# A change to a kernel

A Trainium2 kernel in raw Bass. Each change is traced through the code before it is run; then its result is given, and at the end why.

## The inputs

From the reference program:

~~~python
D_MODEL = 1024
BATCH = 1
SEQ = 2048
DEPTH = 1
N_MIXERS = 2
NORM_EPS = 1e-6
GLA_HEADS = 4
GLA_DK = D_MODEL // 2
GLA_DV = D_MODEL
GLA_DK_HEAD = GLA_DK // GLA_HEADS
GLA_DV_HEAD = GLA_DV // GLA_HEADS
GLA_RANK = 16
GLA_TAU = 16.0
GLA_CHUNK = 64
GLA_IN = 2 * GLA_DK + GLA_DV + GLA_RANK + GLA_DV
DSW_HEADS = 16
DSW_HEAD_DIM = D_MODEL // DSW_HEADS
DSW_WIDTH = DSW_HEADS * DSW_HEAD_DIM
DSW_GROUPS = ((128, 1), (512, 4), (2048, 16))
N_GROUPS = len(DSW_GROUPS)
DSW_IN = N_GROUPS * 3 * DSW_WIDTH + DSW_WIDTH
REL_BUCKETS = 32
REL_MAX_DIST = 2048
CTX_LEN = 256
GRID_W = 64
D_MIX = D_MODEL
D_ATTN = D_MIX // 2
D_CONV = D_MIX - D_ATTN
HEAD_DIM = 64
N_Q_HEADS = D_ATTN // HEAD_DIM
N_KV_HEADS = 2
GROUP = N_Q_HEADS // N_KV_HEADS
ROPE_AXIS_DIM = HEAD_DIM // 2
ROPE_THETA = 10000.0
Q_BLOCK = 128
CONV_WIDTH = 31
CONV_PAD = (CONV_WIDTH - 1) // 2
EPS = 1e-6
Q_LO, Q_HI = 0, D_ATTN
K_LO, K_HI = Q_HI, Q_HI + N_KV_HEADS * HEAD_DIM
D_IN = ZC_HI
def setup_inputs(seed=0):
    out = dict(first_inputs(seed))
    for name, value in second_inputs(seed + 1).items():
        if name != "x":
            out[name + "_2"] = value
    return out
def setup_inputs(seed=0):
    import zlib
    import numpy as np
    out = dict(_drawn_inputs(seed))
    spreads = {}
    factors = {'ctx_2': 8.0,
     'b_mod_2': 4.063,
     'norm_w_2': 3.521,
     'q_norm_w_2': 8.0,
     'k_norm_w_2': 8.0,
     'conv_b_2': 8.0,
     'conv_ln_w_2': 4.416,
     'conv_ln_b_2': 8.0,
     'b_pw_2': 8.0}
    for name, (base, spread) in spreads.items():
        noise = np.random.default_rng([zlib.crc32(name.encode()), seed]).standard_normal(out[name].shape)
        drawn = base * np.exp(spread * noise) if base else spread * noise
        out[name] = __import__('jax').numpy.asarray(drawn.astype(out[name].dtype))
    for name, factor in factors.items():
        out[name] = (out[name] * factor).astype(out[name].dtype)
    return out
~~~

## The kernel

This version passes the check below. Parts that the changes do not touch are left out, as marked.

~~~python
from contextlib import ExitStack
import numpy as np
import concourse.bass as bass
from concourse import mybir
F32 = mybir.dt.float32
F32R = mybir.dt.float32r
U32 = mybir.dt.uint32
ALU = mybir.AluOpType
ACT = mybir.ActivationFunctionType
AX_X = mybir.AxisListType.X
ds = bass.ds
P = 128
SEQ, D = 2048, 1024
KT = D // P
TB = 512
NB = SEQ // TB
NT = TB // P
EPS = 1e-6
UP = 1
GLA_H, GLA_DK, GLA_DV, RANK, CHUNK = 4, 128, 256, 16, 64
# ... lines 21 to 27 left out
GROUPS, GROUP_GAP = 4, 32
# ... lines 29 to 54 left out
def modulation(nc, d, keep):
    with ExitStack() as ctx:
# ... lines 57 to 86 left out
        with nc.Block() as block:
            @block.sync
            def _(sp):
# ... lines 90 to 100 left out
                for name, src in (("sel", "sel"), ("reset", "reset"), ("w_alpha", "gla_w_alpha")):
                    sp.dma_start(keep[name][:], d[src]).then_inc(keep["consts"], 16)
            @block.scalar
            def _(act):
# ... lines 105 to 124 left out
                for n in range(NS):
                    act.wait_ge(slab_used, UP + n + 1)
                    for g in range(GROUPS if n < NS - 1 else GROUPS // 2):
                        part = slice(GROUP_GAP * g, GROUP_GAP * g + 1)
                        act.activation(rows[part, WC * n:WC * (n + 1)], bank[n % 2][part, :], ACT.Copy).then_inc(row_copied, 1)
# ... lines 130 to 175 left out
            def _(dve):
                dve.memset(vrows[:], 0.0).then_inc(rows_clear, 1)
                dve.wait_ge(cols_made, UP + 1)
                dve.tensor_copy(cols[:], ps_cols[:]).then_inc(cols_copied, 1)
                dve.wait_ge(tanh_made, UP + 1)
                dve.wait_ge(cols_copied, UP + 1)
                dve.scalar_tensor_tensor(csil[:], ctan[:], 1.0, cols[:, 0:24], ALU.add, ALU.mult).then_inc(mod_step, 1)
                dve.wait_ge(mod_step, UP + 1)
                dve.tensor_scalar(csil[:], csil[:], 0.5, None, ALU.mult).then_inc(silu_made, 1)
                dve.tensor_scalar(keep["half_gn"][:], col("gla_norm_g"), 0.5, None, ALU.mult).then_inc(mod_step, 1)
                for c in range(1, KT):
                    dve.wait_ge(x_squared, UP + c + 1)
                    if c > 1:
                        dve.wait_ge(x_added, UP + c - 1)
                    dve.tensor_tensor(total[:], square[:, 0, :] if c == 1 else total[:], square[:, c % 2, :], ALU.add).then_inc(x_added, 1)
                dve.wait_ge(x_summed, UP + 1)
                dve.tensor_scalar(mean[:], ps_sum[:], 1.0 / D, EPS, ALU.mult, ALU.add).then_inc(x_mean, 1)
                dve.wait_ge(x_rs0, UP + 1)
                newton_rsqrt(dve, root[:], mean[:], step_t[:], x_step, 0)
                dve.wait_ge(x_step, UP + 4)
                for c in range(KT):
                    dve.tensor_tensor(xr[:, c, :], xr[:, c, :], root[:], ALU.mult).then_inc(x_normed, 1)
                dve.wait_ge(slab_used, UP + NS)
                for g in range(GROUPS // 2, GROUPS):
                    part = slice(GROUP_GAP * g, GROUP_GAP * g + 1)
                    dve.tensor_copy(rows[part, WC * (NS - 1):WC * NS], bank[(NS - 1) % 2][part, :]).then_inc(last_copied, 1)
                dve.wait_ge(mods_made, UP + 1)
                dve.tensor_tensor(modv[:, 0, :], ps_mod[:], col("ada_b"), ALU.add).then_inc(mod_step, 1)
                dve.wait_ge(mod_step, UP + 3)
                dve.scalar_tensor_tensor(gains[:, 0, :], modv[:, 0, 8:16], 1.0, col("norm_g"), ALU.add, ALU.mult).then_inc(mod_step, 1)
                dve.wait_ge(mod_step, UP + 4)
                def rest_h(c):
                    dve.wait_ge(h_hi, UP + c + 1)
                    dve.scalar_tensor_tensor(a_lo[:, c, :], xr[:, c, :], modv[:, 0, c:c + 1], a_hi[:, c, :].bitcast(F32), ALU.add, ALU.subtract
                                             ).then_inc(h_lo, 1)
                for c in range(KT):
                    dve.wait_ge(x_normed, UP + c + 1)
                    dve.tensor_scalar(xr[:, c, :], xr[:, c, :], gains[:, 0, c:c + 1], None, ALU.mult).then_inc(x_scaled, 1)
                    if c >= 2:
                        rest_h(c - 2)
                rest_h(KT - 2)
                rest_h(KT - 1)
                dve.wait_ge(h_lo, UP + KT)
def newton_rsqrt(dve, y, v, t, step, n):
    dve.tensor_tensor(t, v, y, ALU.mult).then_inc(step, 1)
    dve.wait_ge(step, UP + n + 1)
    dve.scalar_tensor_tensor(t, t, -0.5, y, ALU.mult, ALU.mult).then_inc(step, 1)
    dve.wait_ge(step, UP + n + 2)
    dve.scalar_tensor_tensor(y, t, 1.5, y, ALU.add, ALU.mult).then_inc(step, 2)
SMALL_STEPS = 14
def small_rsqrt(dve, y, v, t, step, n):
    dve.tensor_scalar(t.bitcast(U32), v.bitcast(U32), 1, None, ALU.logical_shift_right).then_inc(step, 1)
    dve.wait_ge(step, UP + n + 1)
    dve.tensor_scalar(y.bitcast(U32), t.bitcast(U32), -1.0, float(0x5f3759df), ALU.mult, ALU.add).then_inc(step, 1)
    for i in range(3):
        dve.wait_ge(step, UP + n + 2 + 4 * i)
        newton_rsqrt(dve, y, v, t, step, n + 2 + 4 * i)
def gla_block(nc, d, keep):
    NPROJ = 24
# ... lines 235 to 240 stand in the diff
        n = len(LATER_AT) * (b - 1) + LATER_AT.index(j)
        return n if n < len(IN2_COLS) else None
    with ExitStack() as ctx:
        sb, ps, sem = pools(nc, ctx, "gla")
        cols, modv, gains, ident = keep["cols"], keep["modv"], keep["gains"], keep["ident"]
        def col(name):
            at, n = VROWS[name]
            return cols[:, at:at + n]
        a_hi, a_lo = keep["a_hi"], keep["a_lo"]
        xr = keep["xr"]
        o_t = keep["x1"]
        xrc = sb("xrc", [P, 2, TB])
        qk = sb("qk", [P, 2, GLA_H, TB])
        v_tok = sb("v_tok", [P, NT, D])
        zb = sb("zb", [P, GLA_H, TB])
        eb = sb("eb", [P, GLA_H, TB])
        tmp = sb("tmp", [P, 6, TB])
        w_raw = keep["w_raw"]
        w_hi, w_lo = keep["w_hi"][0:3], keep["w_lo"][0:3]
        w2_hi, w2_lo = keep["w_hi"][3], keep["w_lo"][3]
        glr_raw, w_alpha, sel, reset, ones = (keep[n] for n in ("glr_raw", "w_alpha", "sel", "reset", "ones"))
        glr_hi = sb("glr_hi", [P, KT, RANK], F32R)
        glr_lo = sb("glr_lo", [P, KT, RANK], F32R)
        glr_t = sb("glr_t", [RANK, TB])
        qe, qb, ke, kd, kdt, att = (sb(n, [P, GLA_H, P]) for n in ("qe", "qb", "ke", "kd", "kdt", "att"))
        dec = sb("dec", [P, GLA_H, 2])
        s_in = sb("s_in", [P, 2, GLA_H, GLA_DV])
        s_mid = sb("s_mid", [P, GLA_H, GLA_DV])
        on = sb("on", [P, D])
        ost = sb("ost", [P, 4, GLA_H])
        G = [ps(f"bank_g{i}", [P, TB]) for i in range(2)]
        T = [ps(f"bank_t{i}", [P, TB]) for i in range(2)]
        A = ps("bank_a", [P, TB])
        KV = ps("bank_kv", [P, TB])
        O = ps("bank_o", [P, 2, TB])
        def kv_at(h, c):
            return ((KV, T[1]), (A, T[0]))[h // 2][c][:, GLA_DV * (h % 2):GLA_DV * (h % 2 + 1)]
        scores_seen = sem("scores_seen")
        consts, glr_split, cleared = keep["consts"], sem("glr_split"), sem("cleared")
        x_sq, x_added, x_summed, x_mean, x_ln, x_rs0, x_step, x_scaled = (
            sem(n) for n in ("x_sq", "x_added", "x_summed", "x_mean", "x_ln", "x_rs0", "x_step", "x_scaled"))
        h_hi, h_lo = keep["h_hi"], keep["h_lo"]
        x_landed = [sem(f"x_landed{i}") for i in range(2)]
        xr_landed = [sem(f"xr_landed{i}") for i in range(2)]
        w_landed = keep["w_landed"]
        pair_landed = [sem(f"pair_landed{s}") for s in range(3)]
        w_kept = [sem(f"w_kept{s}") for s in range(3)]
        w2_rounded, w2_rest, w2_kept = sem("w2_rounded"), sem("w2_rest"), sem("w2_kept")
        w_rounded, w_rest, proj, proj_out = sem("w_rounded"), sem("w_rest"), sem("proj"), sem("proj_out")
        glr_done, glr_copied, z, zc, zstep, la, scan = (
            sem(n) for n in ("glr_done", "glr_copied", "z", "zc", "zstep", "la", "scan"))
        vt, v_copied = sem("vt"), sem("v_copied")
        dif, exps, qs_dve, qs_pool = sem("dif"), sem("exps"), sem("qs_dve"), sem("qs_pool")
        a_done, kd_done, kdt_copied, at_done = sem("a_done"), sem("kd_done"), sem("kdt_copied"), sem("at_done")
        kv, smid, snew, o_done = sem("kv"), sem("smid"), sem("snew"), sem("o_done")
        osq, oms, ors_step, on_done, ot, ot_copied = (
            sem(n) for n in ("osq", "oms", "ors_step", "on_done", "ot", "ot_copied"))
# ... lines 298 to 301 left out
        u_sq, u_added, u_sum, u_ms, u_ln, u_rs0, u_step, u_scaled, u_hi_made, u_lo_made, u_stored = (
            sem(n) for n in ("u_sq", "u_added", "u_sum", "u_ms", "u_ln", "u_rs0", "u_step", "u_scaled", "u_hi_made", "u_lo_made",
                             "u_stored"))
        u_mean, u_root = on[:, 0:TB], on[:, TB:2 * TB]
        u_early, pair_early = keep["u_early"], keep["pair_early"]
        WC = TB
        NS = 3 * D // WC
        csil, group_sum = keep["csil"], keep["group_sum"]
        wslab = (v_tok[:].rearrange("p t n -> p (t n)").rearrange("p (k n) -> p k n", k=KT), o_t)
        mod_row = [on[0:GROUP_ROWS, WC * i:WC * (i + 1)] for i in range(2)]
        mod_bank, mod_at = T[1], O[:, 0, 0:6 * KT].rearrange("p (j v) -> p j v", v=2)
        slab_landed = [sem(f"slab_landed{i}") for i in range(2)]
        rows_clear, slab_used, row_copied, row_turned, mod_step = (
            sem(n) for n in ("rows_clear", "slab_used", "row_copied", "row_turned", "mod_step"))
        w_in = d["gla_w_in"].rearrange("(k p) n -> p k n", p=P)
        w_out = d["gla_w_out"].rearrange("(k p) n -> p k n", p=P)
        x_t = d["x_t"].rearrange("(c p) t -> p c t", p=P)
        h1t = d["h1t"].rearrange("(c p) t -> p c t", p=P)
        u_of = {part: d[part].rearrange("(c p) t -> p c t", p=P) for part in ("u_hi", "u_lo")}
        def tok(t):
            return slice(P * t, P * (t + 1))
        nc.all_engine_barrier()
        with nc.Block() as block:
            @block.sync
            def _(sp):
                def load_raw(n):
                    g, col0 = n // 4, P * (n % 4)
                    src, at = (w_in, g * TB) if g < 4 else (w_in, g * TB + RANK) if g < 6 else (w_out, (g - 6) * TB)
                    if n >= 2:
                        sp.wait_ge(w_rest, UP + n - 1)
                    sp.dma_start(w_raw[n % 2][:], src[:, :, at + col0:at + col0 + P]).then_inc(w_landed[n % 2], 16)
                def keep_split(n):
                    sp.wait_ge(w_rest, UP + n + 1)
                    for part, tile in (("w1_hi", w_hi[n % 3]), ("w1_lo", w_lo[n % 3])):
                        sp.dma_start(d[part][n], tile[:].rearrange("p k n -> p (k n)").bitcast(F32)).then_inc(w_kept[n % 3], 16)
                def load_pair(n):
                    j = n % NW
                    sp.wait_ge(proj, UP + n - 2)
                    if n < NW + 3:
                        sp.wait_ge(w_kept[n % 3], UP + 32 * (n // 3))
                    if n < 2 * NW:
                        sp.wait_ge(w_kept[j % 3], UP + 32 * (j // 3 + 1))
                    for part, tile in (("w1_hi", w_hi[n % 3]), ("w1_lo", w_lo[n % 3])):
                        sp.dma_start(tile[:].rearrange("p k n -> p (k n)").bitcast(F32), d[part][j]).then_inc(pair_landed[n % 3], 16)
                w_in2 = d["w_in_2"].rearrange("(k p) n -> p k n", p=P)
                def load_later(m):
                    if m >= 2:
                        sp.wait_ge(w2_rest, UP + m - 1)
                    else:
                        sp.wait_ge(w_rest, UP + NW - 1 + m)
                    sp.dma_start(w_raw[m % 2][:], w_in2[:, :, IN2_COLS[m]:IN2_COLS[m] + P]).then_inc(w_landed[m % 2], 16)
                def keep_later(m):
                    sp.wait_ge(w2_rest, UP + m + 1)
                    for part, tile in (("w2_hi", w2_hi), ("w2_lo", w2_lo)):
                        sp.dma_start(d[part][m], tile[:].rearrange("p k n -> p (k n)").bitcast(F32)).then_inc(w2_kept, 16)
                def load(n):
                    if n < NW:
# ... lines 359 to 368 stand in the diff
                def load_early_u():
                    for half in range(2):
                        chunks = slice(4 * half, 4 * half + 4)
                        for part, dst in (("u_hi", a_hi), ("u_lo", a_lo)):
                            sp.dma_start(dst[:, chunks, :].bitcast(F32), u_of[part][:, chunks, 0:TB]).then_inc(u_early[half], 16)
                def store_h1(b):
                    sp.wait_ge(h1, UP + b * 8 + 8)
                    sp.dma_start(h1t[:, :, ds(b * TB, TB)], o_t[:]).then_inc(h1_stored, 16)
                for b in range(NB):
                    for j in range(NW):
                        if b == 0:
                            keep_split(j)
                        load(b * NW + j + 2)
                        if b == 0 and j == NW - 1:
                            load_later(0)
                        m = later_tile(b, j)
                        if m is not None and m + 1 < len(IN2_COLS):
                            load_later(m + 1)
                        m = later_tile(b, j - 2)
                        if m is not None:
                            keep_later(m)
                        c = j - 23
                        if 0 <= c < KT:
                            sp.wait_ge(x1, UP + b * 8 + max(c - 1, 0))
                            sp.dma_start(xrc[:, c % 2, :], x_t[:, c, b * TB:(b + 1) * TB]).then_inc(xr_landed[c % 2], 16)
                            if c in (1, 2) and b + 1 < NB:
                                half = slice(4 * (c - 1), 4 * c)
                                sp.wait_ge(y_lo, UP + b * 8 + 4 * c)
# ... lines 397 to 409 stand in the diff
                load_early_pair(0)
                sp.wait_ge(proj, UP + NB * NW)
                load_early_u()
                load_early_pair(1)
            @block.gpsimd
            def _(pool):
                pool.memset(att[:], 0.0).then_inc(cleared, 1)
                pool.memset(s_in[:, 0, :, :], 0.0).then_inc(cleared, 1)
                def later_rest(b, j):
                    m = later_tile(b, j)
                    if m is not None:
                        pool.wait_ge(w2_rounded, UP + m + 1)
                        pool.tensor_tensor(w2_lo[:], w_raw[m % 2][:], w2_hi[:].bitcast(F32), ALU.subtract).then_inc(w2_rest, 1)
                def ahead(n):
                    later_rest(n // NW, n % NW)
                    if n + 1 < NW:
                        pool.wait_ge(w_rounded, UP + n + 2)
                        pool.tensor_tensor(w_lo[(n + 1) % 3][:], w_raw[(n + 1) % 2][:], w_hi[(n + 1) % 3][:].bitcast(F32),
                                           ALU.subtract).then_inc(w_rest, 1)
                def decay_k(b, t):
                    u = b * PER + t
                    pool.wait_ge(exps, UP + u * 5 + 2)
                    pool.wait_ge(a_done, UP + u)
                    pool.tensor_tensor(ke[:], qk[:, 1, :, tok(t)], tmp[:, 1, :].rearrange("p (h i) -> p h i", h=4), ALU.mult).then_inc(qs_pool, 1)
                    pool.wait_ge(exps, UP + u * 5 + 4)
                    pool.wait_ge(kd_done, UP + u)
                    pool.tensor_tensor(kd[:], qk[:, 1, :, tok(t)], tmp[:, 3, :].rearrange("p (h i) -> p h i", h=4), ALU.mult).then_inc(qs_pool, 1)
                ahead(-1)
                for b in range(0, NB):
                    for g in range(0, 3):
                        for s in range(4):
                            ahead(b * NW + g * 4 + s)
                    for s in range(4):
                        ahead(b * NW + 12 + s)
                        if s == 2:
                            decay_k(b, 0)
                    for t in range(PER):
                        ahead(b * NW + 16 + 2 * t)
                        if t + 1 < PER:
                            decay_k(b, t + 1)
                        ahead(b * NW + 17 + 2 * t)
                    for g in range(0, 2):
                        for s in range(4):
                            ahead(b * NW + 24 + g * 4 + s)
            @block.tensor
            def _(pe):
                def gemm(group, s, banks=G, first_wait=None, between=None):
                    m = group * 4 + s
                    hi, lo = w_hi[m % 3], w_lo[m % 3]
                    if m < NW:
                        pe.wait_ge(w_rest, UP + m + 1)
                    else:
                        pe.wait_ge(pair_landed[m % 3], UP + 32 * (m // 3 - (NW - m % 3 + 2) // 3 + 1))
                    for k in range(KT):
                        if k == BETWEEN_AT and between is not None:
                            between()
                        if first_wait is not None:
# ... lines 467 to 608 left out
            def _(act):
# ... lines 610 to 657 left out
                def decays(b, t):
# ... lines 659 to 663 left out
                    for n, (src, scale) in enumerate(((eb[:, :, tok(0)], 1 / 16), (eb[:, :, tok(0)], -1 / 16),
                                                      (zb[:, :, tok(t)], 1 / 16), (eb[:, :, tok(1)], 1 / 16))):
                        act.activation(tmp[:, n, :].rearrange("p (h i) -> p h i", h=4), src, ACT.Exp, scale=scale).then_inc(exps, 1)
# ... lines 667 to 677 left out
                for b in range(0, NB):
# ... lines 679 to 684 left out
                                       scale=float(GLA_DK) ** -0.5 if j < 4 else 1.0).then_inc(proj_out, 1)
                        if b == 0 and 1 <= j < NS - 1:
                            act.wait_ge(slab_used, UP + j)
                            load_slab(j + 1)
                        if b:
                            if j == 0:
                                rsqrt_x1(b - 1)
                            if j in (1, 2):
                                for c in range(4 * (j - 1), 4 * j):
                                    square_h1(b - 1, c)
                            if j == 4:
                                root_of_h(b - 1)
                            if j in (5, 6):
                                for c in range(4 * (j - 5), 4 * (j - 4)):
                                    round_u(b - 1, c)
                    at0 = VROWS["gla_b_alpha"][0]
                    for h, bank in enumerate((O[:, 0, :], O[:, 1, :], A[:], KV[:])):
                        act.wait_ge(z, UP + b * 4 + h + 1)
                        act.activation(zb[:, h, :], bank, ACT.Identity, bias=cols[:, at0 + h:at0 + h + 1]).then_inc(zc, 1)
                    for j in range(8):
                        round_next(b * 8 + 2 + j // 4, j % 4)
                        if j == 6:
                            decays(b, 0)
                        if j >= 2:
                            act.wait_ge(vt, UP + b * 8 + j - 1)
                        act.wait_ge(proj, UP + b * NW + 8 + j + 1)
                        act.activation(tmp[:, 4 + j % 2, :], G[j % 2][:], ACT.Copy).then_inc(proj_out, 1)
                        if j == 0:
                            act.wait_ge(zc, UP + b * 4 + 4)
                            act.wait_ge(h1, UP + b * 8)
                            act.activation(eb[:], zb[:], ACT.Abs).then_inc(zstep, 1)
                        if j == 1:
                            act.wait_ge(zstep, UP + b * 3 + 1)
                            act.activation(eb[:], eb[:], ACT.Exp, scale=-1.0).then_inc(zstep, 1)
                        if j == 2:
                            act.wait_ge(zstep, UP + b * 3 + 2)
                            act.activation(eb[:], eb[:], ACT.Ln, bias=1.0).then_inc(zstep, 1)
                    def copy_kdt(t):
                        act.wait_ge(kd_done, UP + b * PER + t + 1)
                        act.activation(kdt[:].rearrange("p h i -> p (h i)"), KV[:], ACT.Copy).then_inc(kdt_copied, 1)
                    copy_kdt(0)
                    for t in range(PER):
                        u = b * PER + t
                        act.wait_ge(ot, UP + u * 2)
                        for h in range(GLA_H):
                            act.wait_ge(o_done, UP + u * 4 + 2 + h // 2 * 2)
                            act.activation(on[:, GLA_DV * h:GLA_DV * (h + 1)], O[:, h // 2, GLA_DV * (h % 2):GLA_DV * (h % 2 + 1)],
                                           ACT.Square, accum_out=ost[:, 0, h:h + 1]).then_inc(osq, 1)
                        round_next(b * 8 + 4 + t // 2, 2 * (t % 2))
                        act.wait_ge(ors_step, UP + u * SMALL_STEPS + SMALL_STEPS)
                        act.wait_ge(osq, UP + u * 4 + 4)
                        for h in range(GLA_H):
                            act.activation(on[:, GLA_DV * h:GLA_DV * (h + 1)], O[:, h // 2, GLA_DV * (h % 2):GLA_DV * (h % 2 + 1)],
                                           ACT.Copy, scale=ost[:, 2, h:h + 1]).then_inc(on_done, 1)
                        if t + 1 < PER:
                            decays(b, t + 1)
                        for i in range(2):
                            r = 2 * t + i
                            if i == 1:
                                round_next(b * 8 + 4 + t // 2, 2 * (t % 2) + 1)
                                act.wait_ge(u_stored, UP + b * 32)
                                for half in range(2):
                                    act.wait_ge(ot, UP + u * 2 + half + 1)
                                    act.activation(o_t[:, 4 * half:4 * half + 4, tok(t)], T[half][:].rearrange("p (c i) -> p c i", c=4),
                                                   ACT.Copy).then_inc(ot_copied, 1)
                                if t + 1 < PER:
                                    copy_kdt(t + 1)
                            act.wait_ge(proj, UP + b * NW + 16 + r + 1)
                            if r >= 2:
                                act.wait_ge(r_done, UP + b * 8 + r - 1)
                            act.activation(tmp[:, 4 + r % 2, :], G[r % 2][:], ACT.Tanh, scale=0.5).then_inc(tanh_r, 1)
                    act.wait_ge(proj, UP + b * NW + NPROJ)
                    for c in range(KT):
                        act.wait_ge(y_done, UP + b * 8 + c + 1)
                        act.activation(a_hi[:, c, :], xr[:, c, :], ACT.Copy).then_inc(y_hi, 1)
                    def square_x1(c):
                        act.wait_ge(x1, UP + b * 8 + c + 1)
                        if c >= 2:
                            act.wait_ge(sq_added, UP + b * (KT - 1) + max(c - 2, 1))
                        act.activation(tmp[:, c % 2, :], o_t[:, c, :], ACT.Square).then_inc(sq, 1)
                    for c in range(KT):
                        round_next(b * 8 + 6 + c // 4, c % 4)
                        if c and b + 1 < NB:
                            square_x1(c - 1)
                        if c in (3, 4) and b + 1 < NB:
                            squares_of_x(b + 1, c - 3)
                        if c == 5 and b + 1 < NB:
                            root_of_x(b + 1)
                    if b + 1 < NB:
                        for c in range(KT):
                            round_h(b + 1, c)
                        square_x1(KT - 1)
            @block.vector
            def _(dve):
                def add_squares_of_x(b, chunks):
                    for c in chunks:
                        dve.wait_ge(x_sq, UP + (b - 1) * 8 + c + 1)
                        if c == 1:
                            dve.wait_ge(exps, UP + b * PER * 5)
                        else:
                            dve.wait_ge(x_added, UP + (b - 1) * (KT - 1) + c - 1)
                        dve.tensor_tensor(eb[:, 2, :], tmp[:, 2, :] if c == 1 else eb[:, 2, :], tmp[:, 2 + c % 2, :], ALU.add).then_inc(x_added, 1)
                def mean_of_x(b):
                    dve.wait_ge(x_summed, UP + b)
                    dve.tensor_scalar(eb[:, 0, :], O[:, 1, :], 1.0 / D, EPS, ALU.mult, ALU.add).then_inc(x_mean, 1)
                def newton_of_x(b):
                    dve.wait_ge(x_rs0, UP + b)
                    newton_rsqrt(dve, eb[:, 1, :], eb[:, 0, :], eb[:, 2, :], x_step, (b - 1) * 4)
                    dve.wait_ge(x_step, UP + b * 4)
                def scale_x(b, chunks):
                    for c in chunks:
                        dve.scalar_tensor_tensor(xr[:, c, :], xr[:, c, :], gains[:, 0, c:c + 1], eb[:, 1, :], ALU.mult, ALU.mult).then_inc(x_scaled, 1)
                def split_h(b):
                    for c in range(KT):
                        dve.wait_ge(h_hi, UP + b * 8 + c + 1)
                        dve.scalar_tensor_tensor(a_lo[:, c, :], xr[:, c, :], modv[:, 0, c:c + 1], a_hi[:, c, :].bitcast(F32),
                                                 ALU.add, ALU.subtract).then_inc(h_lo, 1)
                def norm_x1(b):
                    dve.wait_ge(sqs, UP + b + 1)
                    dve.tensor_scalar(eb[:, 0, :], O[:, 0, :], 1.0 / D, EPS, ALU.mult, ALU.add).then_inc(tv, 1)
                    dve.wait_ge(trs0, UP + b + 1)
# ... lines 806 to 815 left out
                def split_u(b):
# ... lines 817 to 824 left out
                    def rest_of_u(c):
                        dve.wait_ge(u_hi_made, UP + b * 8 + c + 1)
                        dve.scalar_tensor_tensor(xr[:, c, :].bitcast(F32R), xr[:, c, :], modv[:, 1, c:c + 1], o_t[:, c, :],
                                                 ALU.add, ALU.subtract).then_inc(u_lo_made, 1)
# ... lines 829 to 855 left out
                def copy_row(n):
# ... lines 857 to 859 left out
                    for g in range(GROUPS):
                        part = slice(GROUP_GAP * g, GROUP_GAP * g + 2)
                        dve.tensor_copy(mod_row[n % 2][part, :], mod_bank[part, :]).then_inc(row_copied, 1)
# ... lines 863 to 870 left out
                dve.wait_ge(mod_step, UP + 4)
                for b in range(0, NB):
                    if b:
                        norm_x1(b - 1)
                        split_u(b - 1)
                    for j in range(8):
                        if j == 6:
                            decay_q(b, 0)
                        dve.wait_ge(vt, UP + b * 8 + j + 1)
                        dve.tensor_copy(v_tok[:, :, tok(j)], T[j % 2][:].rearrange("p (t i) -> p t i", t=NT)).then_inc(v_copied, 1)
                        if j == 2:
                            dve.wait_ge(zstep, UP + b * 3 + 3)
                            dve.scalar_tensor_tensor(eb[:], zb[:], 0.0, eb[:], ALU.min, ALU.subtract).then_inc(la, 1)
                            dve.wait_ge(la, UP + b + 1)
                        if j == 3:
                            for h in range(GLA_H):
                                dve.tensor_tensor_scan(zb[:, h, :], reset[:], eb[:, h, :], 0.0, ALU.mult, ALU.add).then_inc(scan, 1)
                        if j == 4:
                            dve.wait_ge(scan, UP + b * 4 + 4)
                            logdiffs(b, 0)
                    def mask_scores(t):
                        dve.wait_ge(cleared, UP + 2)
                        dve.wait_ge(a_done, UP + b * PER + t + 1)
                        dve.sem_inc(scores_seen, 1)
                        dve.copy_predicated(att[:], sel[:].rearrange("p (h i) -> p h i", h=1).broadcast_to([P, GLA_H, P]),
                                            A[:].rearrange("p (h i) -> p h i", h=4)).then_inc(at_done, 1)
                    def gate_y(c):
                        dve.scalar_tensor_tensor(xr[:, c, :], xr[:, c, :], keep["half_gn"][:, c % 2:c % 2 + 1], o_t[:, c, :],
                                                 ALU.mult, ALU.mult).then_inc(y_done, 1)
                    mask_scores(0)
                    for t in range(PER):
                        u = b * PER + t
                        dve.wait_ge(exps, UP + u * 5 + 5)
                        for h in range(GLA_H):
                            dve.wait_ge(kv, UP + u * 4 + 2 + h // 2 * 2)
                            dve.scalar_tensor_tensor(s_mid[:, h, :], s_in[:, t % 2, h, :], dec[:, h, 0:1], kv_at(h, 0),
                                                     ALU.mult, ALU.add).then_inc(smid, 1)
                        for h in range(GLA_H):
                            dve.wait_ge(smid, UP + u * 4 + h + 1)
                            dve.scalar_tensor_tensor(s_in[:, 1 - t % 2, h, :], s_mid[:, h, :], dec[:, h, 1:2], kv_at(h, 1),
                                                     ALU.mult, ALU.add).then_inc(snew, 1)
                        if t + 1 < PER:
                            logdiffs(b, t + 1)
                        dve.wait_ge(osq, UP + u * 4 + 4)
                        dve.tensor_scalar(ost[:, 1, :], ost[:, 0, :], 1.0 / GLA_DV, EPS, ALU.mult, ALU.add).then_inc(oms, 1)
                        dve.wait_ge(oms, UP + u + 1)
                        small_rsqrt(dve, ost[:, 2, :], ost[:, 1, :], ost[:, 3, :], ors_step, u * SMALL_STEPS)
                        if t + 1 < PER:
                            decay_q(b, t + 1)
                        for i in range(2):
                            r = 2 * t + i
                            if i == 1 and t + 1 < PER:
                                mask_scores(t + 1)
                            if r == 7:
                                dve.wait_ge(ot_copied, UP + b * 8 + 8)
                                dve.wait_ge(r_done, UP + b * 8 + 7)
                                for c in range(7):
                                    gate_y(c)
                            dve.wait_ge(tanh_r, UP + b * 8 + r + 1)
                            if r == 0:
                                dve.wait_ge(u_stored, UP + b * 32)
                            dve.scalar_tensor_tensor(xr[:, r, :], tmp[:, 4 + r % 2, :], 1.0, G[r % 2][:], ALU.add, ALU.mult).then_inc(r_done, 1)
                    def rest_of_y(c):
                        dve.wait_ge(y_hi, UP + b * 8 + c + 1)
                        dve.tensor_tensor(a_lo[:, c, :], xr[:, c, :], a_hi[:, c, :].bitcast(F32), ALU.subtract).then_inc(y_lo, 1)
                    rest_of_y(0)
                    dve.wait_ge(r_done, UP + b * 8 + 8)
                    gate_y(7)
                    for c in range(1, KT):
                        rest_of_y(c)
                    def add_squares(c):
                        dve.wait_ge(sq, UP + b * 8 + c + 1)
                        if c == 1:
                            dve.wait_ge(exps, UP + (b + 1) * PER * 5)
                        else:
                            dve.wait_ge(sq_added, UP + b * (KT - 1) + c - 1)
                        dve.tensor_tensor(eb[:, 3, :], tmp[:, 0, :] if c == 1 else eb[:, 3, :], tmp[:, c % 2, :], ALU.add).then_inc(sq_added, 1)
                    def add_x(c):
                        dve.wait_ge(proj, UP + b * NW + NPROJ + c + 1)
                        dve.wait_ge(xr_landed[c % 2], UP + b * 64 + 16 * (c // 2) + 16)
                        dve.scalar_tensor_tensor(o_t[:, c, :], G[c % 2][:], modv[:, 0, 16 + c:17 + c], xrc[:, c % 2, :],
                                                 ALU.mult, ALU.add).then_inc(x1, 1)
                    for c in range(KT - 1):
                        add_x(c)
                        if c >= 2 and b + 1 < NB:
                            add_squares(c - 1)
                        if b + 1 < NB:
                            if c == 3:
                                add_squares_of_x(b + 1, range(1, 4))
                            if c == 4:
                                add_squares_of_x(b + 1, range(4, KT))
                                mean_of_x(b + 1)
                            if c == 5:
                                newton_of_x(b + 1)
                                scale_x(b + 1, range(0, 4))
                            if c == 6:
                                scale_x(b + 1, range(4, KT))
                    if b + 1 < NB:
                        split_h(b + 1)
                    add_x(KT - 1)
                    if b + 1 < NB:
                        add_squares(KT - 2)
                        add_squares(KT - 1)
                dve.wait_ge(x1, UP + 8 * NB)
HD, NQH, NKV = 64, 8, 2
KEYS, CTX = SEQ + 256, 256
TAPS, PAD = 31, 15
LAG = 16
CONV_AT = TB + LAG
def projections(nc, d, keep):
    NW = 22
    RING = 4
    NCH = 4
    NTAP = NCH * TAPS
    LATE = 4
    OWN = [[7] * 7 + [6] * 3 + [5] * 2 + [4, 3, 3, 4, 4, 5]] * 2 + [[7] + [6] * 8 + [7] + [6] * 2 + [5] * 2 + [4] * 4] + [
        [8, 8, 8, 7, 8, 7, 8, 7, 8, 7] + [7, 7, 6, 6, 6, 6, 5, 5]]
    def taps_of_turn(b, j):
        if j >= LATE:
            done = sum(OWN[b][:j - LATE])
            return [(b, m) for m in range(done, done + OWN[b][j - LATE])]
# ... lines 992 to 997 left out
    with ExitStack() as ctx:
# ... lines 999 to 1004 left out
        UB = 2 * LAG
# ... lines 1006 to 1074 left out
        with nc.Block() as block:
            @block.sync
            def _(sp):
# ... lines 1078 to 1080 left out
                for dst, src in ((head_sum[:], "head_sum"), (spread_raw, "head_spread"), (ones[:], "ones"), (conv_rows, "conv_w_2")):
                    sp.dma_start(dst, d[src]).then_inc(consts, 16)
                def load_u(b):
                    for part, dst in (("u_hi", u_hi), ("u_lo", u_lo)):
                        sp.dma_start(dst[b % 2][:].bitcast(F32), d[part].rearrange("(c p) t -> p c t", p=P)[:, :, b * TB:(b + 1) * TB]
# ... lines 1086 to 1099 left out
                def store_q(b, i):
                    sp.wait_ge(q_done, UP + b * 5 + i + 1)
                    dst = (d["qt"][P * i:P * (i + 1), ds(b * TB, TB)] if i < 4 else
                           d["kt"][:, ds(b * TB + CTX, TB)])
                    sp.dma_start(dst, qraw[:, i, :]).then_inc(q_stored, 16)
                for b in range(NB):
# ... lines 1106 to 1108 left out
                    for dst, src in ((cos, "cos"), (sin, "sin")):
                        sp.dma_start(dst[:], d[src][:, ds(b * TB, TB)]).then_inc(cs_landed, 16)
                    for j in range(NW):
                        if j == 4 and b:
                            sp.wait_ge(taps, UP + b * NTAP)
                            sp.dma_start(conv_y[:, 2:4, ds(b * TB, TB)], conv_acc[:, 2:4, 0:TB]).then_inc(conv_stored[1], 16)
                        if j == 17:
                            sp.wait_ge(taps, UP + b * NTAP + NTAP // 2)
                            sp.dma_start(conv_y[:, 0:2, ds((b + 1) * TB, window(b))], conv_acc[:, 0:2, 0:window(b)]).then_inc(conv_stored[0], 16)
# ... lines 1118 to 1127 left out
                        if j == 16:
                            sp.wait_ge(v_out, UP + b + 1)
                            sp.dma_start(vtok[:, ds(b * NT + CTX // P, NT), :], vout).then_inc(v_stored, 16)
                        if 16 <= j < 21:
                            swap_q(b, j - 16)
                        if j >= 14:
                            i = j - 14
                            sp.wait_ge(z_done, UP + b * 8 + i + 1)
                            dst = d["za" if i < 4 else "zc"][P * (i % 4):P * (i % 4 + 1), ds(b * TB, TB)]
# ... lines 1137 to 1271 left out
            def _(act):
# ... lines 1273 to 1281 left out
                def load_pair(n):
                    j = n % NW
                    for part, tile in (("w2_hi", w_hi[n % RING]), ("w2_lo", w_lo[n % RING])):
                        act.dma_start(tile[:].rearrange("p k n -> p (k n)").bitcast(F32), d[part][j]).then_inc(pair_landed[n % RING], 16)
# ... lines 1286 to 1391 left out
            def _(dve):
# ... lines 1393 to 1408 left out
                def tap(b, m):
                    c, k = m // (2 * TAPS) * 2 + m % 2, m % (2 * TAPS) // 2
                    src = conv_in[:, c, ds(b * TB + (UB - LAG - PAD + k), window(b))]
                    acc = conv_acc[:, c, 0:window(b)]
                    if k == 0:
                        dve.tensor_scalar(acc, src, conv_w[:, c, 0:1], None, ALU.mult).then_inc(taps, 1)
                    else:
                        dve.wait_ge(taps, UP + b * NTAP + m - 1)
                        dve.scalar_tensor_tensor(acc, src, conv_w[:, c, k:k + 1], acc, ALU.mult, ALU.add).then_inc(taps, 1)
# ... lines 1418 to 1438 left out
                for b in range(NB):
                    for j in range(NW):
                        if j < 8 and j % 2:
# ... lines 1442 to 1444 left out
                            dst = conv_in[:, j // 2, ds(b * TB + UB, TB)]
# ... lines 1446 to 1509 left out
def attention(nc, d, keep):
# ... lines 1511 to 1523 left out
    with ExitStack() as ctx:
# ... lines 1525 to 1541 left out
        S = [ps(f"bank_s{i}", [P, TB]) for i in range(SBANKS)]
# ... lines 1543 to 1595 left out
        with nc.Block() as block:
            @block.sync
            def _(sp):
                sp.dma_start(ones[:], d["ones"]).then_inc(ones_landed, 16)
                def load_q(i, s):
                    row, col = (i // NB) * HD, (i % NB) * TB
                    for half in range(2):
                        sp.dma_start(q_raw[s][HD * half:HD * (half + 1), :], d["qt"][ds(row, HD), ds(col, TB)]).then_inc(q_landed[s], 16)
# ... lines 1604 to 1619 left out
                def body(i, s, g, before, after):
# ... lines 1621 to 1625 left out
                    for n in tiles_in(i):
# ... lines 1627 to 1632 left out
                        src = (d["w_pw_2"].rearrange("(k p) n -> p k n", p=P)[:, 2 * n:2 * n + 2, :] if n < 2 else
                               d["w_out_2"][P * (n - 2):P * (n - 1), :])
                        dst = w_raw[n % 2].rearrange("p (k n) -> p k n", k=2) if n < 2 else w_raw[n % 2]
                        sp.dma_start(dst, src).then_inc(w_landed[n % 2], 16)
# ... lines 1637 to 1639 left out
                    if before is not None:
                        sp.wait_ge(o_done, UP + i)
                        sp.dma_start(d["att"][ds(((i - 1) // NB) * HD, HD), ds(((i - 1) % NB) * TB, TB)], o_out[:]).then_inc(o_stored, 16)
# ... lines 1643 to 1969 left out
def output(nc, d, keep):
    NC = 4
    TILES = NC + KT
    with ExitStack() as ctx:
# ... lines 1974 to 2003 left out
        with nc.Block() as block:
            @block.sync
            def _(sp):
# ... lines 2007 to 2011 left out
                with sp.Fori(0, NB) as b:
# ... lines 2013 to 2015 left out
                    sp.dma_start(y[:], y_src[:, :, ds(nxt * TB + CONV_AT, TB)]).then_inc(y_landed, 16)
                    sp.wait_ge(gated, UP + 8 * b + 4)
                    sp.sem_inc(loads_begun, 1)
                    sp.dma_start(at[:], tiles("att")[:, :, ds(nxt * TB, TB)]).then_inc(at_landed, 16)
                    sp.wait_ge(f_lo_done, UP + 8 * b + 8)
                    sp.sem_inc(loads_begun, 1)
                    sp.dma_start(z[:, 0:NC, :], tiles("za")[:, :, ds(nxt * TB, TB)]).then_inc(za_landed, 16)
                    sp.dma_start(z[:, NC:KT, :], tiles("zc")[:, :, ds(nxt * TB, TB)]).then_inc(zc_landed, 16)
                    for c in range(KT):
                        sp.wait_ge(x_out, UP + 8 * b + c + 1)
                        sp.sem_inc(loads_begun, 1)
                        sp.dma_start(d["out"][P * c:P * (c + 1), ds(b * TB, TB)], h1[:, c, :]).then_inc(stored, 16)
                    sp.wait_ge(stored, UP + 16 * KT * b + 16 * KT)
                    sp.sem_inc(loads_begun, 1)
                    sp.dma_start(h1[:], tiles("h1t")[:, :, ds(nxt * TB, TB)]).then_inc(h1_landed, 16)
# ... lines 2031 to 2034 left out
            def _(pe):
                def sums(b, bank, ready, src, done):
                    pe.wait_ge(ready, UP + (b + 1) * (NC - 1))
                    pe.matmul(bank[:], ones[:], src, start=True, stop=True).then_inc(done, 1)
# ... lines 2039 to 2266 left out
~~~

## The check

Each version is built for the chip and then run in the instruction-level simulator with its race detector on. The run must end, and the outputs must be finite and agree with the reference within bounds. A version can fail by a data race, a semaphore race, a deadlock, NaN or inf, wrong values, a read of memory that it has not written, or a refusal by the build. The simulator fills memory that was never written with NaN and refuses most reads of bytes that still belong to an earlier tile. The race detector takes semaphore waits and drains, with what follows from them, as order. Queue order serves between TensorE's matmuls and transposes, except in the row-tile case below; on another engine it does not order a compute instruction's write after an earlier compute instruction's read, whatever the distance. It also counts as data races, when nothing orders them, two engines on one PSUM bank and 32-partition quadrant, reads included; two matmuls from different row tiles of one tiling mode into one bank and quadrant; and two Pool instructions in which different Q7 cores both read or both write the same 16 partitions, the cores being counted from each operand's start partition. A wait on an engine's compute instruction covers its earlier compute instructions. Most reads of SBUF or PSUM bytes last written under another tensor's name are refused, padding included.

## Change 1, to the kernel above

~~~diff
--- before.py
+++ after.py
@@ -235,6 +235,7 @@
     NW = NPROJ + KT
     PER = NT
     LATER_AT = (0, 3, 6, 9, 12, 15, 24, 28)
+    U_AT = {9: (0, 1), 10: (2, 3), 11: (4,), 12: (5,), 13: (6,), 14: (7,)}
     def later_tile(b, j):
         if not b or j not in LATER_AT:
             return None
@@ -359,10 +360,10 @@
                         load_raw(n)
                     elif n < NB * NW:
                         load_pair(n)
-                def store_u(b):
-                    sp.wait_ge(u_lo_made, UP + b * 8 + 8)
+                def store_u(b, c):
+                    sp.wait_ge(u_lo_made, UP + b * 8 + c + 1)
                     for part, src in (("u_hi", o_t), ("u_lo", xr)):
-                        sp.dma_start(u_of[part][:, :, ds(b * TB, TB)], src[:]).then_inc(u_stored, 16)
+                        sp.dma_start(u_of[part][:, c, ds(b * TB, TB)], src[:, c, :]).then_inc(u_stored, 16)
                 def load_early_pair(n):
                     for part, tile in (("w2_hi", keep["w_hi"][n]), ("w2_lo", keep["w_lo"][n])):
                         sp.dma_start(tile[:].rearrange("p k n -> p (k n)").bitcast(F32), d[part][n]).then_inc(pair_early[n], 16)
@@ -397,13 +398,14 @@
                                 sp.dma_start(xr[:, half, :], x_t[:, half, (b + 1) * TB:(b + 2) * TB]).then_inc(x_landed[c - 1], 16)
                         if j == 3 and b:
                             store_h1(b - 1)
-                        if j == 9 and b:
-                            store_u(b - 1)
+                        if j in U_AT and b:
+                            for c in U_AT[j]:
+                                store_u(b - 1, c)
                         if j == 20 and b == NB - 1:
                             sp.wait_ge(w2_kept, UP + 32 * len(IN2_COLS))
                             load_early_pair(3)
                 sp.wait_ge(h1_stored, UP + 16 * (NB - 1))
-                sp.wait_ge(u_stored, UP + 32 * (NB - 1))
+                sp.wait_ge(u_stored, UP + 32 * KT * (NB - 1))
                 sp.wait_ge(proj, UP + NB * NW - 2)
                 load_early_pair(2)
                 sp.wait_ge(proj, UP + NB * NW - 1)
~~~

### Trace

1. The diff, in order.
 - Hunk 1 adds the Python table `U_AT`, mapping SP loop trips 9..14 to chunks 0..7.
 - Hunk 2 turns `store_u(b)` into `store_u(b, c)`. The wait becomes `u_lo_made >= UP + b*8 + c + 1`. Each call issues two DMAs, of `o_t[:, c, :]` and `xr[:, c, :]` into `u_hi` and `u_lo` in DRAM, each adding 16 to `u_stored`.
 - Hunk 3 replaces the one call at `j == 9` with calls at j = 9..14, and scales the closing SP wait to `UP + 32 * KT * (NB - 1)`.

2. Coverage of `U_AT`. The chunks are 0,1 at j=9, 2,3 at j=10, then 4, 5, 6, 7 at j=11, 12, 13, 14. All eight appear once. The `b` guard stays, so blocks 1, 2, 3 store u of blocks 0, 1, 2. Nothing is lost or doubled.

3. Shapes. `u_of[part][:, c, ds(b * TB, TB)]` is [128, 512] and `src[:, c, :]` is [128, 512], with partitions in dim 0 and a contiguous last dim. For b=0, c=7 the DRAM rows are 896..1023 and the columns 0..511. For b=2 the columns are 1024..1535. Both stay in bounds, and these are plain fp32 DMAs issued from SP, so no cast is involved.

4. Is each chunk ready when it is read? `rest_of_u(c)` waits `u_hi_made >= UP + b*8 + c + 1`, reads `o_t[:, c, :]`, writes `xr[:, c, :]` and increments `u_lo_made` by 1.
 - For block 0, chunk 0 is stored at `u_lo_made >= 2`, chunk 4 at 6 and chunk 7 at 9.
 - The n-th DVE increment belongs to chunk n-1 if the calls come in chunk order. The calling loop is in left-out lines, but the old form needed all eight, and chunk order matches the `u_hi_made` waits.
 - The wait covers the xr write and, through `u_hi_made`, the o_t write. The producer side closes.

5. Could SP hang? The old code asked for all eight increments at j=9. The new code asks for two there and for the eighth only at j=14, so each demand is weaker or later. The loads of following weight pairs are held back no more than before at j=9. No cycle is visible.

6. The total of `u_stored`. Before, one block gave 2 * 16 = 32, and three blocks gave 96. After, one block gives 8 * 2 * 16 = 256, and three give 768. The closing SP wait is now 1 + 32*8*3 = 769, that is the base of 1 plus 768. It is reachable and demands every increment, so the DRAM side at the end is covered.

7. Who else waits on `u_stored`? Two printed consumers are untouched by the diff.
 - ACT, at i=1 of every t in each block: `act.wait_ge(u_stored, UP + b * 32)`, followed by ACT copies of `T[half]` into `o_t[:, 4*half:4*half+4, tok(t)]`.
 - DVE, at r=0: `dve.wait_ge(u_stored, UP + b * 32)`, followed by the write of `xr[:, 0, :]`, with r = 1..7 writing the other chunks later.
 Both overwrite exactly the bytes that the u stores read.

8. Values for b=0. The wait is for 1, the base, and no store has been issued. This is harmless, as before.

9. Values for b=1. The wait is for 33. Before the change, 33 was base plus both whole-tile DMAs, the complete set. Now sixteen DMAs add 256, to reach 257, and 33 stands for an eighth of them. For b=2 the wait is for 65, already passed during block 1, when the count climbs to 257. For b=3 it is for 97, passed as well. The last two waits say nothing about the stores of their own block.

10. Does another line order those stores before the overwrites? SP issues chunk 7 at j=14 of block b.
 - ACT and DVE do wait on `proj` and on `tanh_r` around projection 16, and weight-pair loads that SP issues after the stores feed those matmuls through `pair_landed`. That chain shows only that the stores were issued.
 - The Trainium skill's page on DMA states that two DMAs on one queue are not ordered in completion, and that each of up to 16 engines posts its own increment. A landed weight pair therefore does not prove that a store has finished reading `o_t` or `xr`.
 - `h1` and `h1_stored` concern a different store, and the printed consumers take no other store semaphore here. Nothing closes the gap.

11. Which increments can satisfy 33? `store_u` holds SP only on `u_lo_made`; no call waits on `u_stored` before the next. Chunk 0's two DMAs and chunk 1's two are issued in the same trip, and the later ones follow without a wait on `u_stored`. Thirty-two units can come from chunk 0's hi and lo, from chunk 0's hi and chunk 1's hi, or from partial increments of several DMAs. The same DMA page warns of this when in-flight DMAs share one semaphore: early completions of a later transfer can fill the count of an earlier one.

12. Compare the old form for this property. Block 0's pair was the only contribution up to 33, and block 1's pair could start only after consumers that waited for 33 had rewritten `xr` and `o_t`. Each partial threshold had one possible set of increments. The new threshold of 33 lies inside a group of sixteen increments.

13. Order of the two defects. DVE's wait at r=0 of block 1 comes immediately before its write to `xr[:, 0, :]`, and ACT's wait comes before its write to `o_t`. The ambiguous wait is met before the unprotected overwrite. Real timing may let every store finish long before, so values might come out right, but the detector goes by proven order and the ambiguity holds on every schedule.

14. Weighing. Shapes, producer waits, chunk coverage and the final SP wait hold. The fault is in the two unchanged waits `UP + b * 32` against a semaphore that now rises by 256 a block. First forecast is a semaphore race on `u_stored` at block 1, since 33 can be met by different unordered DMA increments. Right behind it stands the data race of the DVE and ACT overwrites of `xr` and `o_t` against stores still reading them, which is the alternative if the detector reports memory first.

Verdict before the run: it fails with a semaphore race (chance of passing: 3 in 100).

### Result

The version failed with a data race.

~~~text
RaceCondition: Single-core race (core 0)
WRITE(mid_x1) without proper synchronization with prior op READ(mid_x1) that updates gla_u_stored to 241, but this WRITE only waited on gla_u_stored >= 225. The prior op is SDMA packets on HWDGE queue of SP (qSPDynamicHW) engines 0,1,2,3,4,5,6,7,8,9,10,11,12,13,14,15 (#182 on engine 0).
Prior Instruction I-830 :  SP DMACopy wait:S[gla_u_lo_made]>=9 out=[dt.float32@scratch_u_hi_set+1835008:[[2048, 128], [1, 512]]] in=[dt.float32@mid_x1_set+3584:[[4096, 128], [1, 512]]] queue=qSPDynamicHW mode=Copy oob_is_err=True cce_op=AluOpType.bypass single_packet=False ant_dge_precooked=True  update:S[gla_u_stored]+=16
Current Instruction I-6739 : ACT Activation wait:S[gla_ot]>=11 out=[dt.float32@mid_x1_set+2048:[[4096, 128], [512, 4], [1, 128]]] in=[dt.float32@gla_bank_t1_set:[[512, 128], [1, 512]], 0, 1, 0] func=ActivationFunctionType.Copy  update:S[gla_ot_copied]++1
~~~

## Trying a fix

Steps 7 and 9 found it: both consumers still wait for `UP + b * 32`. ACT's `gla_ot>=11` copy is block 1, half 1, overwriting chunks 4 to 7. The store raising `gla_u_stored` to 241 reads chunk 7 of `u_hi`; the proven 225 covers only chunks 0 to 6.

~~~diff
--- before.py
+++ after.py
@@ -745,5 +745,5 @@
                             if i == 1:
                                 round_next(b * 8 + 4 + t // 2, 2 * (t % 2) + 1)
-                                act.wait_ge(u_stored, UP + b * 32)
+                                act.wait_ge(u_stored, UP + b * 32 * KT)
                                 for half in range(2):
                                     act.wait_ge(ot, UP + u * 2 + half + 1)
@@ -931,5 +931,5 @@
                             dve.wait_ge(tanh_r, UP + b * 8 + r + 1)
                             if r == 0:
-                                dve.wait_ge(u_stored, UP + b * 32)
+                                dve.wait_ge(u_stored, UP + b * 32 * KT)
                             dve.scalar_tensor_tensor(xr[:, r, :], tmp[:, 4 + r % 2, :], 1.0, G[r % 2][:], ALU.add, ALU.mult).then_inc(r_done, 1)
                     def rest_of_y(c):
~~~

Blocks 1, 2 and 3 now wait for 257, 513 and 769, each the full count of the stores issued so far, and the next block's stores come after these waits. SP reaches chunk 7 at j = 14, needing only earlier projections and `u_lo_made`, so no cycle appears in the printed lines. What remains is a left-out line that waits on `u_stored` with the old scale, which seems unlikely. Chance of passing: 90 in 100.

The patched version passed the check.

The pass confirms that the two larger counts close the reported race; neither hunk was run alone, nor the version on a chip. It is a cure that keeps the per-chunk stores, but even chunk 0 is rewritten only after all eight have landed. The forecast's "needing only earlier projections and `u_lo_made`" is false: SP also waits on `h1`, `w_kept` and `w2_rest`. Its word on left-out lines was a guess. The store that raises `gla_u_stored` to 241 reads chunk 7 of `o_t` and writes it to `u_hi`; it does not read `u_hi`, as the try says.

## Why change 1 failed

A wait on the semaphore that a group of DMAs shares proves that group done only when it asks for the group's full count. Without that, a store's read can still be ordered before an overwrite through a later DMA whose landing is waited for: within one ring, a later packet's write follows an earlier packet's read. Before the change, each block's wait asked for both whole-tile DMAs. A chip could be harmed: the late store may read new values into `u_hi`; no chip run shows it.

The trace in hindsight. Steps 7 to 9 found the stale count, but steps 13 and 14 ranked a semaphore race first, and the run reported the data race that step 14 held second. Step 13's "the ambiguity holds on every schedule" is not borne out: ACT passed its wait for 33 before the reported write, and no semaphore race was reported.

Step 10 is false where it says "That chain shows only that the stores were issued" and "A landed weight pair therefore does not prove that a store has finished reading `o_t` or `xr`". Pairs and stores go through one SP queue and span 128 partitions, so all 16 engines: a pair issued after a store and fully landed proves that store's read. The step also took the pair of projection 16 as issued after all the stores. SP issues it at j=14 in `load(b * NW + j + 2)`, after chunk 6's stores but before chunk 7's. ACT's `proj` wait at r=0 is the likely source of the credited 225.

Step 13 also put DVE's write of `xr[:, 0, :]` forward. DVE first waits on `tanh_r`, which follows the same `proj` wait, so chunk 0 is covered; chunk 7 of `xr` is written only at r=7, after projection 23. That DVE race is likely absent, though no run tested it alone. The bytes exposed are likely those of `o_t` chunk 7, in ACT's half=1 copy. The patched version passed with both waits raised.

To carry over. When one DMA is split into several on one semaphore, recount every wait on it and raise those that no other order covers, and follow each overwritten chunk to the last DMA that other waits already cover before choosing between a semaphore race and a data race.
